# A change to a kernel

A Trainium2 kernel in raw Bass. Each change is traced through the code before it is run; then its result is given, and at the end why.

## The inputs

From the reference program:

~~~python
D_MODEL = 1024
BATCH = 1
SEQ = 256
DEPTH = 2
N_MIXERS = 2
HEAD_DIM = 64
N_HEADS = D_MODEL // HEAD_DIM
MIX_WIDTH = N_HEADS * HEAD_DIM
N_KV_A = max(1, N_HEADS // 8)
N_KV_B = max(1, N_HEADS // 4)
WINDOW = 128
MOBA_BLOCK = 256
MOBA_TOPK = 3
MOBA_Q_CHUNK = 16
ROPE_THETA = 10000.0
NORM_EPS = 1e-5
NEG = -1e30
N_LAYERS_A = (DEPTH + 1) // 2
N_LAYERS_B = DEPTH // 2
IN_A = 2 * MIX_WIDTH + 2 * N_KV_A * HEAD_DIM
IN_B = 2 * MIX_WIDTH + 2 * N_KV_B * HEAD_DIM
N_ATTN_HEADS = 8
N_KV_HEADS = 2
GQA_GROUP = N_ATTN_HEADS // N_KV_HEADS
ATTN_WIDTH = N_ATTN_HEADS * HEAD_DIM
KV_WIDTH = N_KV_HEADS * HEAD_DIM
ROPE_DIM = HEAD_DIM // 4
ROPE_THETA_2 = 500000.0
DILATED_PATTERNS = ((128, 1), (512, 4), (2048, 16))
ATTN_BLOCK = 128
SSM_HEAD_DIM = 64
SSM_HEADS = 16
SSM_INNER = SSM_HEADS * SSM_HEAD_DIM
SSM_GROUPS = 2
D_STATE = 128
CONV_WIDTH = 4
CHUNK = 128
CONV_CH = SSM_INNER + 2 * SSM_GROUPS * D_STATE
MIX_WIDTH_2 = ATTN_WIDTH + SSM_INNER
Q_END = ATTN_WIDTH
def setup_inputs(seed=0):
    out = dict(first_inputs(seed))
    for name, value in second_inputs(seed + 1).items():
        if name != "x":
            out[name + "_2"] = value
    return out
def setup_inputs(seed=0):
    import zlib
    import numpy as np
    out = dict(_drawn_inputs(seed))
    spreads = {}
    factors = {'norm_g': 4.859,
     'conv_b_2': 4.152,
     'ssm_norm_2': 2.849,
     'norm_ffn_2': 3.151,
     'final_norm_2': 2.86}
    for name, (base, spread) in spreads.items():
        noise = np.random.default_rng([zlib.crc32(name.encode()), seed]).standard_normal(out[name].shape)
        drawn = base * np.exp(spread * noise) if base else spread * noise
        out[name] = __import__('jax').numpy.asarray(drawn.astype(out[name].dtype))
    for name, factor in factors.items():
        out[name] = (out[name] * factor).astype(out[name].dtype)
    return out
~~~

## The kernel

This version passes the check below. Parts that the changes do not touch are left out, as marked.

~~~python
import math
from contextlib import ExitStack
import numpy as np
import concourse.bass as bass
from concourse import mybir
F32 = mybir.dt.float32
F32R = mybir.dt.float32r
BF16 = mybir.dt.bfloat16
I32 = mybir.dt.int32
ALU = mybir.AluOpType
ACT = mybir.ActivationFunctionType
AXX = mybir.AxisListType.X
S, D, P = 256, 1024, 128
M = S // P
KD = D // P
HD = 64
NEG = -1e30
EPS = 1e-5
SCALE = HD ** -0.5
FF = 2816
KF = FF // P
UPW = 256
NUP = FF // UPW
SSM = 1024
CONV = SSM + 512
NST = 128
SH = 16
NCT = CONV // P
RAW, SPLIT = 3, 3
SETUP_AT = 4
AHEAD = 2
CH = 8 * 272
NSCR = 4
QC = 3 * P
C_ID, C_U, C_CT = 0, P, 2 * P
C_COS, C_SIN, C_INV = C_CT + QC, C_CT + QC + 2 * HD, C_CT + QC + 4 * HD
C_KEEP = C_INV + 8
C_MASK = C_KEEP
C_SEL = C_MASK + 3 * QC + P
C_ALL = C_SEL + 32
M_SCAN, M_SEL = 3 * QC, 3 * QC + P
def constants():
    t, u = np.arange(P)[:, None], np.arange(P)[None, :]
    tiles = ((0, 0), (1, 0), (1, 1))
    delta = [t + P * q - u - P * k for q, k in tiles]
# ... lines 46 to 71 left out
class Step:
    def __init__(self, kind, i, *, loads=None, outs=None, needs=None, first=None, last=None, size=None,
                 buf=None, before=None, src=None, dst=None, k0=None, m=None, n=None, u=None, g=None, j=None,
                 t=None, q=None, bank=None, banks=None, obank=None, block=None, gain=None, added=None,
                 of=None, what=None, rstd=None, att=None, head=None, pair=None, half=None, p=None, pv=None,
                 oev=None, den=None, es=None, z=None, nkv=None, dt=None, kind_of=None, ev=None, rope=None,
                 layer=None, conv=None, soft=None, sums=None, xback=None, bback=None, state=None,
                 decay=None, mg=None):
        self.kind, self.i = kind, i
        self.loads, self.outs, self.needs, self.size = loads, outs, needs, size
        self.first, self.last = first, last
        self.buf, self.before, self.src, self.dst, self.k0 = buf, before, src, dst, k0
# ... lines 84 to 86 left out
        self.att, self.head, self.pair, self.half, self.p, self.pv = att, head, pair, half, p, pv
        self.oev, self.den, self.es, self.z = oev, den, es, z
        self.nkv, self.dt, self.kind_of, self.ev, self.rope = nkv, dt, kind_of, ev, rope
        self.layer, self.conv, self.soft, self.sums = layer, conv, soft, sums
        self.xback, self.bback, self.state, self.decay = xback, bback, state, decay
class Bank:
    def __init__(self, at, before):
        self.at, self.before, self.freed = at, before, None
class Schedule:
    def __init__(self):
        self.steps, self.count, self.blocks, self.banks = [], {}, [], []
        self.parts, self.quarters, self.gains = 0, [], []
        self.soon, self.filled, self.added, self.turned, self.oturned = [], {}, {}, {}, {}
        self.heads, self.loaded, self.mult_flips, self.plain_flips = 0, 0, 0, 0
    def step(self, kind, **of):
        s = Step(kind, self.count.get(kind, 0), **of)
        self.count[kind] = s.i + 1
        self.steps.append(s)
        return s
    def bank(self):
        n = len(self.banks)
        b = Bank(n % NSCR, self.banks[n - NSCR] if n >= NSCR else None)
        assert b.before is None or b.before.freed is not None, "a bank is taken before it is freed"
        self.banks.append(b)
        return b
    def block(self, width):
        g = len(self.blocks)
        b = {"pair": g % 2, "width": width, "before": self.blocks[g - 2] if g >= 2 else None,
             "evac": [None, None], "ready": [None, None]}
        self.blocks.append(b)
        return b
    def goes_on(self, work=()):
        if self.soon:
            self.soon.pop(0)()
        for f in work:
            f()
    def chunk(self, loads, outs, needs, first, last, beside=()):
        order = [(b, wd, ts, m) for b, wd, ts in outs for m in range(M)]
        s = self.step("chunk", loads=loads, outs=order, needs=needs, first=first, last=last,
                      size=sum(x[0] for x in loads))
        self.goes_on(beside)
        assert self.step("rest", of=s).i == s.i
        if last:
            for b, _, _, m in order[:-1]:
                self.parts += 1
                b["ready"][m] = ("part", self.parts)
            order[-1][0]["ready"][M - 1] = ("chunk_tensor", s.i + 1)
        return s
    def quarter(self, kind, **of):
        n = len(self.quarters)
        s = self.step(kind, buf=n % 2, before=self.quarters[n - 2] if n >= 2 else None, **of)
        self.quarters.append(None)
        return s
    def turn(self, src, dst, k0, m):
        b = self.bank()
        s = self.step("turn", src=src, dst=dst, k0=k0, m=m, bank=b)
        b.freed = (s, "vector")
        self.quarters[self.quarters.index(None)] = s
        return s
    def gain(self, src):
        if src is not None:
            self.loaded += 1
        g = {"src": src, "i": len(self.gains), "loaded": self.loaded, "users": [], "made": None}
        self.gains.append(g)
        return g
def attention(sc, n):
    a = sc.att
    if 2 <= n <= a["heads"] + 1:
        b = sc.bank()
        s = sc.step("flip", head=n - 2, att=a, bank=b, p=a["base"] + n - 2,
                    n=len(a["flip"]) + (sc.mult_flips if a["kind"] == "h" else sc.plain_flips))
        b.freed = (s, "vector" if a["kind"] == "h" else "scalar")
        a["flip"].append(s)
# ... lines 160 to 174 left out
def add(sc, block, n, m):
    block["evac"][m] = sc.added[n, m] = sc.step("added", n=n, m=m, block=block)
def times_gain(sc, n, m):
    gain = sc.gain_now
    s = sc.quarter("gained", n=n, m=m, gain=gain, added=sc.added.get((n, m)))
    gain["users"].append(s)
    sc.filled[n, m] = s
def turn_x(sc, n, *ms):
    for m in ms or range(M):
        sc.turned[n, m] = sc.turn(sc.filled[n, m], "x", 4 * n, m)
def squares(sc, n):
    for m in range(M):
        sc.step("square", n=n, m=m, added=sc.added.get((n, m)))
def factor(sc, what):
    a = sc.step("meansq", what=what, of=sc.count["square"])
    sc.rstd = sc.step("newton", what=what, before=a)
def norm_goes_on(sc, mid):
    def second_half():
        turn_x(sc, 1, 0)
        if not mid:
            squares(sc, 0)
    def factors():
        turn_x(sc, 1, 1)
        if mid:
            squares(sc, 0)
            squares(sc, 1)
            factor(sc, "first")
            normed_residual(sc, "mid")
            squares(sc, 0)
            squares(sc, 1)
            factor(sc, "both")
        else:
            squares(sc, 1)
            factor(sc, "h")
    sc.soon += [second_half, factors]
def normed_residual(sc, what):
    for m in range(M):
        s = sc.step("final", m=m, what=what, gain=sc.gain_now, rstd=sc.rstd)
        for n in range(2):
            sc.added[n, m] = s
def project_chunk(sc, w, cols, ks, block, first, last, beside=(), then=()):
    src = [(len(ks) * cw, (w, c0, cw, ks)) for c0, cw in cols]
    width = sum(cw for _, cw in cols)
    outs = [(block, width, [("x", k, i * width) for i, k in enumerate(ks)])]
    need = [[sc.turned[n, m] for n in range(2) if 4 * n in ks] for m in range(M)]
    sc.chunk(src, outs, need, first, last, beside)
    sc.goes_on(then)
def halves(sc, w, cols, a=(), b=(), c=()):
    blk = sc.block(sum(cw for _, cw in cols))
    project_chunk(sc, w, cols, [0, 1, 2, 3], blk, True, False, a, b)
    project_chunk(sc, w, cols, [4, 5, 6, 7], blk, False, True, c)
    return blk
def out_product(sc, w, kt, beside, mid=False):
    bs = [sc.block(512), sc.block(512)]
    c = 0
    for k0 in range(0, kt, 4):
        ks = list(range(k0, k0 + 4))
        end = k0 + 4 == kt
        for n in range(2):
            need = [[sc.oturned[k0 // 4, m]] for m in range(M)]
            def begin(n=n):
                if n == 0:
                    add(sc, bs[0], 0, 0)
                    times_gain(sc, 0, 0)
                else:
                    turn_x(sc, 0, 0)
                    add(sc, bs[1], 1, 0)
                    times_gain(sc, 1, 0)
            between, after = beside.get(c, ((), ()))
            if end:
                between = list(between) + [begin]
            sc.chunk([(4 * 512, (w, n * 512, 512, ks))],
                     [(bs[n], 512, [("o", k, i * 512) for i, k in enumerate(ks)])],
                     need, k0 == 0, end, between)
            sc.goes_on(after)
            c += 1
            if end:
                if n:
                    turn_x(sc, 0, 1)
                add(sc, bs[n], n, 1)
                times_gain(sc, n, 1)
    norm_goes_on(sc, mid)
def evacs(sc, b, kind, **of):
    for m in range(M):
        b["evac"][m] = sc.step(kind, m=m, block=b, rstd=sc.rstd, **of)
    return b["evac"][1]
def turn_keys(sc, a, kr):
    for t in range(a["nkv"] // 2):
        bk = sc.bank()
        s = sc.step("turn_k", t=t, rope=kr, bank=bk)
        bk.freed = (s, "scalar")
        a["tk"].append(s)
def turn_queries(sc, a, j, rq):
    for t in range(2):
        bk = sc.bank()
        s = sc.step("turn_q", j=j, t=t, rope=rq, bank=bk)
        bk.freed = (s, "scalar")
        a["tq"].append(s)
def fill_gates(sc, a, half, z):
    es = sc.step("sink", att=a, half=half) if a["kind"] == "a" else None
    den = sc.step("den", att=a, half=half, es=es, oev=a["oev"][4 * half + 3])
    a["gates"][half] = [sc.quarter("gate" if half and m else "pool_gate", att=a, half=half, m=m, z=z, den=den) for m in range(M)]
def turn_gates(sc, a, half, *ms):
    for m in ms or range(M):
        sc.oturned[half, m] = sc.turn(a["gates"][half][m], "o", 4 * half, m)
def new_attention(sc, which, heads, nkv):
    if sc.heads:
        count_flips(sc)
    a = sc.att = {"kind": which, "heads": heads, "nkv": nkv, "scores": [], "flip": [], "pv": [], "oev": [],
                  "base": sc.heads, "tk": [], "tq": [], "gates": {}}
    sc.heads += heads
    return a
def count_flips(sc):
    if sc.att["kind"] == "h":
        sc.mult_flips += len(sc.att["flip"])
    else:
        sc.plain_flips += len(sc.att["flip"])
def mixer_ab(sc, which, w_in, w_out, nkv, mid=False):
    kvw = nkv * HD
    a = new_attention(sc, which, 16, nkv)
    def att(*ns):
        return [lambda n=n: attention(sc, n) for n in ns]
    kv = [(D, 2 * kvw)]
    b = halves(sc, w_in, [(0, 512)])
    ev = evacs(sc, b, "ev_q", j=0, kind_of=which)
    rq0 = sc.step("pool_rope" if nkv > 2 else "rope_q", j=0, kind_of=which, ev=ev)
    if nkv == 2:
        b = sc.block(2 * kvw)
        project_chunk(sc, w_in, kv, list(range(KD)), b, True, True)
    else:
        b = halves(sc, w_in, kv)
    ev = evacs(sc, b, "ev_kv", nkv=nkv, dt=None)
    kr = sc.step("rope_k", nkv=nkv, kind_of=which, ev=ev)
    if sc.heads == 16:
        bk = sc.bank()
        s = sc.step("taps", bank=bk)
        bk.freed = (s, "scalar")
    b = halves(sc, w_in, [(512, 512)], (), [lambda: turn_queries(sc, a, 0, rq0)], [lambda: turn_keys(sc, a, kr)])
    ev = evacs(sc, b, "ev_q", j=1, kind_of=which)
    rq1 = sc.step("pool_rope", j=1, kind_of=which, ev=ev)
    sc.goes_on(att(0))
    def queries():
        turn_queries(sc, a, 1, rq1)
        if mid:
            sc.step("mid_load", before=a["tq"][-1])
    b = halves(sc, w_in, [(D + 2 * kvw, 512)], att(1, 2), att(3, 4), [queries] + att(5, 6))
    za = evacs(sc, b, "ev_z", j=0, kind_of=which)
    sc.goes_on(att(7, 8))
    if mid:
        sc.gain_now = sc.gain(None)
        sc.gain_now["made"] = sc.step("mid_gain")
    b = halves(sc, w_in, [(D + 2 * kvw + 512, 512)], att(9, 10) + [lambda: fill_gates(sc, a, 0, za)], att(11, 12),
               att(13, 14))
    zb = evacs(sc, b, "ev_z", j=1, kind_of=which)
    sc.goes_on([lambda: turn_gates(sc, a, 0)] + att(15, 16))
    out_product(sc, w_out, KD, {
        0: (att(17, 18) + [lambda: fill_gates(sc, a, 1, zb)], ()),
        1: ([lambda: turn_gates(sc, a, 1, 0)], [lambda: turn_gates(sc, a, 1, 1)])}, mid)
def hybrid(sc, layer, w, last_gain):
    a = new_attention(sc, "h", 8, 2)
    w_in, q0, kv0, z0, x0, dt0 = w["in"], 0, 512, 768, 1792, 3328
    scan = {}
    def att(*ns):
        return [lambda n=n: attention(sc, n) for n in ns]
    def conv(j, u):
        bk = sc.bank()
        s = sc.step("conv", j=j, u=u, bank=bk, ev=scan["ev", j], layer=layer,
                    conv=scan["silu", j - 1] if j else None)
        bk.freed = (s, "vector")
        scan["conv", j] = s
    def conv_silu(j):
        scan["silu", j] = sc.step("conv_silu", j=j, layer=layer, conv=scan["conv", j])
    def evac_x(b, j):
        scan["ev", j] = evacs(sc, b, "ev_x", j=j, conv=scan["conv", j - 1] if j else None)
    def back(j):
        b1, b2 = sc.bank(), sc.bank()
        s = sc.step("xback", j=j, banks=(b1, b2), conv=scan["silu", j + 1], sums=scan["sums"])
        b1.freed = b2.freed = (s, "scalar")
        scan["xback", j] = s
    def bback():
        b1, b2 = sc.bank(), sc.bank()
        s = sc.step("bback", banks=(b1, b2), conv=scan["silu", 0])
        b1.freed = b2.freed = (s, "scalar")
        scan["bback"] = s
    def sums():
        bk = sc.bank()
        scan["sums"] = sc.step("sums", bank=bk, before=scan["soft3"])
        bk.freed = (scan["sums"], "vector")
    def decay(g, m, i):
        bk = sc.bank()
        s = sc.step("decay", q=i, mg=(m, g), bank=bk, sums=scan["sums"], bback=scan["bback"])
        bk.freed = (s, "scalar")
        scan["decay", g, m, i] = s
    def state(g):
        bk = sc.bank()
        s = sc.step("state", g=g, bank=bk, xback=scan["xback", g], bback=scan["bback"])
        bk.freed = (s, "scalar")
        scan["state", g] = s
    def scanned(g, m):
        yb = sc.bank()
        for i in range(2):
            last = sc.step("diag", q=i, m=m, g=g, bank=yb, decay=scan["decay", g, m, i], xback=scan["xback", g])
        ob = None
        if m == 1:
            ob = sc.bank()
            last = sc.step("off", g=g, bank=ob, state=scan["state", g])
        y = sc.step("join", m=m, g=g, bank=yb, obank=ob, last=last, z=scan["z", g], xback=scan["xback", g])
        yb.freed = (y, "vector")
        if ob:
            ob.freed = (y, "vector")
    def group_norm(g):
        ra = sc.step("meansq", what="y", g=g, of=sc.count["join"])
        rb = sc.step("newton", what="y", g=g, before=ra)
        scan["y", g] = []
        for m in range(M):
            s = sc.quarter("ynorm", m=m, g=g, rstd=rb, gain=scan["gain"])
            scan["gain"]["users"].append(s)
            scan["y", g].append(s)
    def turn_y(g, *ms):
        for m in ms or range(M):
            sc.oturned[1 + g, m] = sc.turn(scan["y", g][m], "o", 4 + 4 * g, m)
    def do(f, *x):
        return [lambda: f(*x)]
    b = halves(sc, w_in, [(q0, 512)])
    ev = evacs(sc, b, "ev_q", j=0, kind_of="h")
    rq = sc.step("rope_q", j=0, kind_of="h", ev=ev)
    b = sc.block(272)
    project_chunk(sc, w_in, [(kv0, 256), (dt0, 16)], list(range(8)), b, True, True)
    ev = evacs(sc, b, "ev_kv", nkv=2, dt=layer)
    kr = sc.step("rope_k", nkv=2, kind_of="h", ev=ev)
    def soft(n):
        before = scan.get(f"soft{n - 1}")
        scan[f"soft{n}"] = sc.step(f"soft{n}", layer=layer, ev=ev, before=before)
    b = halves(sc, w_in, [(x0 + SSM, 512)], do(turn_queries, sc, a, 0, rq) + do(soft, 1),
               do(turn_keys, sc, a, kr) + do(soft, 2), att(0) + do(soft, 3))
    evac_x(b, 0)
    sc.goes_on(att(1))
    b = halves(sc, w_in, [(x0, 512)], att(2) + do(sums), do(conv, 0, 0) + att(3), att(4) + do(conv, 0, 1))
    evac_x(b, 1)
    sc.goes_on(att(5) + do(conv_silu, 0))
    b = halves(sc, w_in, [(x0 + 512, 512)], att(6), do(conv, 1, 0) + att(7), att(8) + do(conv, 1, 1))
    evac_x(b, 2)
    sc.goes_on(att(9) + do(conv_silu, 1))
    scan["gain"] = sc.gain(("ssm_norm", layer))
    b = halves(sc, w_in, [(z0, 512)], att(10) + do(fill_gates, sc, a, 0, None), do(conv, 2, 0) + do(bback),
               do(back, 0) + do(conv, 2, 1))
    scan["z", 0] = evacs(sc, b, "ev_z", j=0, kind_of="h")
    sc.goes_on(do(conv_silu, 2) + do(turn_gates, sc, a, 0))
    b = halves(sc, w_in, [(z0 + 512, 512)], do(decay, 0, 0, 0) + do(decay, 0, 0, 1) + do(state, 0),
               do(back, 1) + do(scanned, 0, 0), do(decay, 0, 1, 0) + do(decay, 0, 1, 1))
    scan["z", 1] = evacs(sc, b, "ev_z", j=1, kind_of="h")
    sc.goes_on(do(scanned, 0, 1) + do(group_norm, 0))
    def next_gain():
        sc.gain_now = sc.gain(("norm_ffn", layer))
    out_product(sc, w["out"], 12, {
        0: (do(decay, 1, 0, 0) + do(state, 1), do(decay, 1, 0, 1)),
        1: (do(scanned, 1, 0) + do(turn_y, 0, 0), do(turn_y, 0, 1) + do(decay, 1, 1, 0) + do(decay, 1, 1, 1)),
        2: (do(scanned, 1, 1) + do(group_norm, 1) + do(next_gain), ()),
        3: (do(turn_y, 1, 0), do(turn_y, 1, 1))})
    pend = None
    hturn = []
    for u in range(NUP):
        b = sc.block(2 * UPW)
        for half in range(2):
            ks = list(range(4 * half, 4 * half + 4))
            sc.chunk([(4 * UPW, (w["gate"], u * UPW, UPW, ks)), (4 * UPW, (w["up"], u * UPW, UPW, ks))],
                     [(b, 2 * UPW, [("x", k, i * 2 * UPW) for i, k in enumerate(ks)])],
                     [[sc.turned[half, m]] for m in range(M)], half == 0, half == 1)
            sc.goes_on()
            if half == 0 and pend is not None:
                hturn.append(sc.turn(pend, "h", 2 * pend.u, 0))
                pend = None
        pend = sc.quarter("ev_up", u=u, block=b, rstd=sc.rstd)
        b["evac"] = [pend, pend]
    sc.gain_now = sc.gain(last_gain)
# ... lines 450 to 453 left out
        def first_block_ends():
            for m in range(M):
                add(sc, b0, 0, m)
            for m in range(M):
                if layer == 0:
                    times_gain(sc, 0, m)
# ... lines 460 to 463 left out
    if layer == 0:
        add(sc, b1, 1, 0)
        turn_x(sc, 0)
        add(sc, b1, 1, 1)
        for m in range(M):
            times_gain(sc, 1, m)
        norm_goes_on(sc, False)
    else:
        squares(sc, 0)
        for m in range(M):
            add(sc, b1, 1, m)
        squares(sc, 1)
        factor(sc, "h")
        normed_residual(sc, "end")
def build_schedule(w):
    sc = Schedule()
    sc.gain_now = sc.gain(("norm_g", 0))
    for m in range(M):
        times_gain(sc, 0, m)
    turn_x(sc, 0)
    sc.step("begin")
    for m in range(M):
        times_gain(sc, 1, m)
    turn_x(sc, 1)
    sc.soon += [lambda: squares(sc, 0), lambda: (squares(sc, 1), factor(sc, "h"))]
    sc.gain_now = sc.gain(("norm_g", 1))
    mixer_ab(sc, "a", w["in_a"], w["out0"], 2)
    mixer_ab(sc, "b", w["in_b"], w["out1"], 4, True)
    hybrid(sc, 0, w["h"][0], ("norm_mix", 1))
    hybrid(sc, 1, w["h"][1], ("final", 0))
    return sc
def due(s):
    if s.kind == "begin":
        return [(0, 0), (0, 1)]
    if s.i < 2:
        return {("chunk", 0): [(1, 0), (1, 1)], ("rest", 0): [(2, 0)],
                ("chunk", 1): [(2, 1), (3, 0)], ("rest", 1): [(3, 1)]}[s.kind, s.i]
    return [(s.i + AHEAD, 0 if s.kind == "chunk" else 1)]
def half_of(c, half):
    return slice(half * c.size // 2, (half + 1) * c.size // 2)
PARTS = {
# ... lines 505 to 511 left out
    "soft1": ("vector", "scalar"), "soft2": ("vector", "scalar"), "soft3": ("vector",),
    "sums": ("tensor", "vector", "scalar"), "conv": ("tensor", "scalar", "vector"), "conv_silu": ("scalar",),
    "bback": ("tensor", "scalar"), "xback": ("tensor", "scalar", "gpsimd"), "state": ("tensor", "scalar"),
    "decay": ("tensor", "scalar", "vector"), "diag": ("tensor",), "off": ("tensor",),
    "join": ("vector", "scalar"), "ynorm": ("vector",), "final": ("vector",),
}
def build(nc, t):
    def w3(ap):
        return ap.rearrange("(k p) n -> p k n", p=P)
# ... lines 521 to 523 left out
    sc = build_schedule(w)
# ... lines 525 to 528 left out
    def at(name, shape, dt, where=None):
        size = math.prod(shape[1:]) * (2 if dt == BF16 else 4)
        size = -(-size // 32) * 32
        if where is None:
            where = place[0]
            place[0] += size
        else:
            at.end = max(at.end, where + size)
        return nc.alloc_sbuf_tensor_at(name, shape, dt, offset=where), where + size
    def keep(name, shape, dt=F32):
        return at(name, shape, dt)[0]
# ... lines 540 to 583 left out
    def plan(tag, hybrid_):
        b = {}
        p = [base]
        def put(name, shape, dt=F32, where=None):
            x, e = at(f"{tag}_{name}", shape, dt, p[0] if where is None else where)
            b[name + "_at"] = (p[0] if where is None else where)
            if where is None:
                p[0] = e
            b[name] = x
            return e
# ... lines 594 to 610 left out
        put("q", [P, M, heads * HD])
        if not hybrid_:
            put("pool_rot1", [P, 512])
            put("pool_rot2", [P, 512])
# ... lines 615 to 643 left out
    turns, _ = at("trig_stage3", [P, M, 2, 8], F32, e)
    mid_rows = [at(f"mid_row{i}", [P, D], F32, A["q_at"] + 4 * D * i)[0] for i in range(2)]
    assert max(place[0], at.end) <= 229344, (place[0], at.end)
    psum = [nc.alloc_psum_tensor(f"bank{i}", [P, 512], F32) for i in range(8)]
    sem = {}
    for kind, who in PARTS.items():
        for e in who:
            sem[kind, e] = nc.alloc_semaphore(f"{kind}_{e}")
    raw_in = [nc.alloc_semaphore(f"raw_in{i}") for i in range(RAW)]
    part_done = nc.alloc_semaphore("part_done")
    x_in = nc.alloc_semaphore("x_in")
    const_in = nc.alloc_semaphore("const_in")
    masks_in = nc.alloc_semaphore("masks_in")
    sinks_in = nc.alloc_semaphore("sinks_in")
    small_in = nc.alloc_semaphore("small_in")
    mid_in = nc.alloc_semaphore("mid_in")
    x_first = nc.alloc_semaphore("x_first")
    gain_in = nc.alloc_semaphore("gain_in")
    setup_dve = nc.alloc_semaphore("setup_vector")
    setup_act = nc.alloc_semaphore("setup_scalar")
    out_done = nc.alloc_semaphore("out_done")
    chain = {e: nc.alloc_semaphore(f"chain_{e}") for e in ("vector", "scalar", "gpsimd")}
    links = {"vector": 0, "scalar": 0, "gpsimd": 0}
    def ended(eng, step, who):
        eng.wait_ge(sem[step.kind, who], step.i + 1)
    def freed(eng, bank):
        if bank.before is not None:
            step, who = bank.before.freed
            if step.kind == "flip":
                eng.wait_ge(sem["flip", who], step.n + 1)
            else:
                ended(eng, step, who)
        return psum[4 + bank.at]
    def ready(eng, block, m):
        name, v = block["ready"][m]
        eng.wait_ge(part_done if name == "part" else sem["chunk", "tensor"], v)
        return psum[2 * block["pair"] + m]
    def link(eng, who, ins):
        links[who] += 1
        ins.then_inc(chain[who], 1)
        eng.wait_ge(chain[who], links[who])
    def norm_parts(s):
        if s.what == "y":
            g = slice(2 * s.g, 2 * s.g + 2)
            return rmy[:, 0, g], rmy[:, 1, g], rmy[:, 2, g], newt[:, 1 + s.g, :]
        return sumsq, rms[:, 0, :], rms[:, 2 if s.what == "first" else 1, :], newt[:, 0, :]
    def spread(ap, shape):
        return ap.broadcast_to(shape)
    arrived, total = {}, [0] * RAW
    for c in chunks:
        total[c.i % RAW] += 16 * len(c.loads)
        arrived[c.i] = total[c.i % RAW]
    NSMALL = 6
    program = ExitStack()
    blk = program.enter_context(nc.Block())
    @blk.sync
    def _(sp):
        with nc.allow_non_contiguous_dma("small rows and weights by columns"):
            x = t["x"][0].rearrange("(m p) d -> p m d", p=P)
            sp.dma_start(cst[:, 0:P], t["cst"][:, 0:P]).then_inc(const_in, 16)
            sp.dma_start(h[:, :, 0:512], x[:, :, 0:512]).then_inc(x_first, 16)
            def load(c):
                slot = raw[c.i % RAW]
                if c.i >= RAW:
                    sp.wait_ge(sem["chunk", "vector"], 2 * (c.i - RAW + 1))
                off = 0
                for n, (size, (wt, c0, cw, ks)) in enumerate(c.loads):
                    src = wt[:, ks[0]:ks[-1] + 1, c0:c0 + cw]
                    if len(c.loads) == 1:
                        dst = slot[:, 0:size].rearrange("p (k n) -> p k n", n=cw)
                    else:
                        full = c.size // len(ks)
                        dst = slot[:, 0:c.size].rearrange("p (k n) -> p k n", n=full)[:, :, off:off + cw]
                        off += cw
                    sp.dma_start(dst, src).then_inc(raw_in[c.i % RAW], 16)
            load(chunks[0])
            sp.dma_start(h[:, :, 512:D], x[:, :, 512:D]).then_inc(x_in, 16)
            load(chunks[1])
            load(chunks[2])
            for s in sc.steps:
                if s.kind == "chunk" and s.i + RAW < len(chunks):
                    load(chunks[s.i + RAW])
            for i in range(M):
                sp.wait_ge(sem["final", "vector"], M + i + 1)
                sp.dma_start(t["out"][0, i * P:(i + 1) * P, :], h[:, i, :]).then_inc(out_done, 16)
            sp.wait_ge(out_done, 16 * M)
    @blk.tensor
    def _(pe):
        def transpose(out, in_):
            return nc.tensor.transpose(out, in_, ident)
        pe.wait_ge(const_in, 16)
        for s in sc.steps:
            if s.kind in ("chunk", "rest"):
# ... lines 737 to 742 left out
                r = c.i % SPLIT
                per = len(c.outs) // 2
                for n, (b, wd, ts, m) in enumerate(c.outs[half * per:(half + 1) * per]):
                    if c.first and b["before"]:
                        e = b["before"]["evac"][m]
                        ended(pe, e, "vector" if e.kind in ("added", "ev_up") else "scalar")
                    bank = psum[2 * b["pair"] + m]
                    for i, (name, k, off) in enumerate(ts):
                        if half == 0 and n == 0 and 2 * i == len(ts):
                            pe.wait_ge(sem["chunk", "vector"], 2 * c.i + 2)
                        still = [x[:, k, m * P:(m + 1) * P] for x in src[name]]
                        for j, (a, mv) in enumerate(((0, hi), (0, lo), (1, hi))):
                            last = nc.tensor.matmul(
                                bank[:, 0:wd], still[a], mv[r][:, off:off + wd],
                                start=c.first and i == 0 and j == 0,
                                stop=c.last and i == len(ts) - 1 and j == 2)
                    if c.last and (half == 0 or n < per - 1):
                        last.then_inc(part_done, 1)
# ... lines 761 to 775 left out
            elif s.kind == "turn_k":
                B = A if s.rope.kind_of != "h" else Hb
# ... lines 778 to 784 left out
            elif s.kind == "turn_q":
                B = A if s.rope.kind_of != "h" else Hb
# ... lines 787 to 793 left out
            elif s.kind == "scores":
                a, hd = s.att, s.head
                B = Hb if a["kind"] == "h" else A
# ... lines 797 to 807 left out
            elif s.kind == "flip":
                a = s.att
                B = Hb if a["kind"] == "h" else A
# ... lines 811 to 816 left out
            elif s.kind == "pv":
                a, hd = s.att, s.head
                B = Hb if a["kind"] == "h" else A
# ... lines 820 to 837 left out
            elif s.kind == "conv":
                ended(pe, s.ev, "scalar")
                bank = freed(pe, s.bank)
                for i in range(2):
                    for m in range(M):
                        c0 = (2 * s.u + i) * P
                        last = transpose(bank[:, (2 * i + m) * P:(2 * i + m + 1) * P], Hb["xin"][:, m, c0:c0 + P])
                last.then_inc(sem["conv", "tensor"], 1)
            elif s.kind == "bback":
                ended(pe, s.conv, "scalar")
                ct = Hb["cT"]
                bank = freed(pe, s.banks[0])
                for m in range(M):
                    for g in range(2):
                        c0 = (2 * m + g) * P
                        nc.tensor.matmul(bank[:, c0:c0 + P], ct[:, 8 + g, m * P:(m + 1) * P],
                                         ct[:, 10 + g, m * P:(m + 1) * P], start=True, stop=True)
                bank = freed(pe, s.banks[1])
                for g in range(2):
                    last = transpose(bank[:, g * P:(g + 1) * P], ct[:, 8 + g, 0:P])
                last.then_inc(sem["bback", "tensor"], 1)
            elif s.kind == "xback":
                ended(pe, s.conv, "scalar")
                for m in range(M):
                    bank = freed(pe, s.banks[m])
# ... lines 863 to 865 left out
            elif s.kind == "state":
                ended(pe, s.xback, "gpsimd")
                ended(pe, s.bback, "scalar")
                bank = freed(pe, s.bank)
                nc.tensor.matmul(bank[:, :], Hb["bt"][:, s.g, :], Hb["xgd"][:, s.g * 512:(s.g + 1) * 512],
# ... lines 871 to 882 left out
            elif s.kind == "diag":
                ended(pe, s.decay, "vector")
                ended(pe, s.xback, "gpsimd")
                bank = freed(pe, s.bank) if s.i % 2 == 0 else psum[4 + s.bank.at]
                for i in range(4):
                    hh = 8 * s.g + 4 * (s.q % 2) + i
                    c0 = (4 * (s.q % 2) + i) * HD
                    last = nc.tensor.matmul(bank[:, c0:c0 + HD], Hb[f"MT{s.decay.i % 2}"][:, i, :],
                                            Hb["xg"][:, s.m, hh * HD:(hh + 1) * HD], start=True, stop=True)
                last.then_inc(sem["diag", "tensor"], 1)
            elif s.kind == "off":
                ended(pe, s.state, "scalar")
                bank = freed(pe, s.bank)
                nc.tensor.matmul(bank[:, :], Hb["cT"][:, 10 + s.g, P:S], Hb["st"][:, s.g * 512:(s.g + 1) * 512],
                                 start=True, stop=True).then_inc(sem["off", "tensor"], 1)
    @blk.scalar
    def _(act):
        def split(c, half):
            if half == 0:
                act.wait_ge(raw_in[c.i % RAW], arrived[c.i])
            if half == 0 and c.i >= SPLIT:
                act.wait_ge(sem["chunk", "tensor"], c.i - SPLIT + 1)
            cols = half_of(c, half)
            nc.scalar.activation(hi[c.i % SPLIT][:, cols], raw[c.i % RAW][:, cols], ACT.Copy)\
              .then_inc(sem["chunk", "scalar"], 1)
        def done(ins, s):
            ins.then_inc(sem[s.kind, "scalar"], 1)
        def load_small():
            act.dma_start(cst[:, P:C_KEEP], t["cst"][:, P:C_KEEP]).then_inc(const_in, 16)
            act.dma_start(sinks[:, 0, :], t["sinks_a"][0].partition_broadcast(P)).then_inc(sinks_in, 16)
            with nc.allow_non_contiguous_dma("a column of positions"):
                act.dma_start(posi[:, :], t["positions_2"][0].rearrange("(m p) -> p m", p=P)).then_inc(small_in, 16)
            for n, name in enumerate(("dt_bias_2", "a_log_2", "d_skip_2")):
                act.dma_start(small[:, :, n, :], t[name].partition_broadcast(P)).then_inc(small_in, 16)
            act.dma_start(stage[:, :], t["cst"][:, C_KEEP:C_ALL]).then_inc(masks_in, 16)
            act.dma_start(taps_in[0:8 * NCT, :], t["conv_w_2"].rearrange("l t (c p) -> (l t c) p", p=P))\
               .then_inc(small_in, 16)
            act.dma_start(taps_in[8 * NCT:10 * NCT, :], t["conv_b_2"].rearrange("l (c p) -> (l c) p", p=P))\
               .then_inc(small_in, 16)
        junked = []
        def square_sum(x, out, s):
            if junked:
                ended(act, junked[-1], "scalar")
            done(nc.scalar.activation(junk[:, :], x, ACT.Square, accum_out=out), s)
            junked.append(s)
        for s in sc.steps:
            if s.kind in ("begin", "chunk", "rest"):
                if s.kind == "rest" and s.i == 0:
                    load_small()
                if s.kind == "chunk" and s.i == SETUP_AT:
                    act.wait_ge(setup_dve, 2)
                    nc.scalar.activation(sine[:, :, :, :], angle[:, :, :, :], ACT.Sin).then_inc(setup_act, 1)
                    nc.scalar.activation(small[:, :, 1, :], small[:, :, 1, :], ACT.Exp).then_inc(setup_act, 1)
                for i, half in due(s):
                    if i < len(chunks):
                        split(chunks[i], half)
            elif s.kind == "turn":
                act.wait_ge(sem["turn", "tensor"], s.i + 1)
                bank = psum[4 + s.bank.at]
                if s.dst == "h":
                    out = hT[0][:, s.k0:s.k0 + 2, :].rearrange("p k t -> p (k t)")
                    done(nc.scalar.activation(out, bank[:, :], ACT.Copy), s)
                else:
                    dst = (xT if s.dst == "x" else oT)[0]
                    done(nc.scalar.activation(dst[:, s.k0:s.k0 + 4, s.m * P:(s.m + 1) * P],
                                              bank[:, :].rearrange("p (k t) -> p k t", k=4), ACT.Copy), s)
            elif s.kind == "square":
                if s.added is not None:
                    ended(act, s.added, "vector")
                elif s.m == 0:
                    act.wait_ge(x_in if s.n else x_first, 16)
                square_sum(h[:, s.m, s.n * 512:(s.n + 1) * 512], sumsq[:, 2 * s.m + s.n:2 * s.m + s.n + 1], s)
            elif s.kind == "ev_kv":
                ended(act, s.rstd, "vector")
                bank = ready(act, s.block, s.m)
                B = Hb if s.dt is not None else A
                rs = rms[:, 1, s.m:s.m + 1]
                kw = s.nkv * HD
                nc.scalar.activation(B["k"][:, s.m, 0:s.nkv, :], bank[:, 0:kw].rearrange("p (g d) -> p g d", d=HD),
                                     ACT.Copy, scale=rs)
                if s.dt is not None:
                    nc.scalar.activation(B["dtr"][:, s.m, :], bank[:, 256:272], ACT.Copy, scale=rs)
                done(nc.scalar.activation(B["v1"][:, s.m, 0:s.nkv, 0:HD],
                                          bank[:, kw:2 * kw].rearrange("p (g d) -> p g d", d=HD),
                                          ACT.Copy, scale=rs), s)
            elif s.kind == "ev_q":
# ... lines 969 to 972 left out
                B = Hb if s.kind_of == "h" else A
                done(nc.scalar.activation(B["q"][:, s.m, s.j * 512:(s.j + 1) * 512], bank[:, :], ACT.Copy,
                                          scale=rms[:, 1, s.m:s.m + 1]), s)
            elif s.kind == "ev_z":
                bank = ready(act, s.block, s.m)
                B = Hb if s.kind_of == "h" else A
                done(nc.scalar.activation(B["z"][:, s.m, s.j * 512:(s.j + 1) * 512], bank[:, :], ACT.Silu,
                                          scale=rms[:, 1, s.m:s.m + 1]), s)
            elif s.kind == "ev_x":
                bank = ready(act, s.block, s.m)
                if s.conv is not None:
                    ended(act, s.conv, "tensor")
                done(nc.scalar.activation(Hb["xin"][:, s.m, :], bank[:, :], ACT.Copy,
                                          scale=rms[:, 1, s.m:s.m + 1]), s)
# ... lines 987 to 998 left out
            elif s.kind == "turn_k":
                B = A if s.rope.kind_of != "h" else Hb
# ... lines 1001 to 1003 left out
            elif s.kind == "turn_q":
                B = A if s.rope.kind_of != "h" else Hb
# ... lines 1006 to 1009 left out
            elif s.kind == "scores":
                a, hd = s.att, s.head
                B = Hb if a["kind"] == "h" else A
# ... lines 1013 to 1024 left out
            elif s.kind == "oev":
                a = s.att
                B = Hb if a["kind"] == "h" else A
# ... lines 1028 to 1045 left out
            elif s.kind == "conv":
                if s.i == 0:
                    act.wait_ge(sem["taps", "scalar"], 1)
                act.wait_ge(sem["conv", "tensor"], s.i + 1)
                if s.conv is not None:
                    ended(act, s.conv, "scalar")
# ... lines 1052 to 1063 left out
            elif s.kind == "bback":
                act.wait_ge(sem["bback", "tensor"], s.i + 1)
                nc.scalar.activation(Hb["cb"][:, :, :, :].rearrange("p m g l -> p (m g l)"),
                                     psum[4 + s.banks[0].at][:, :], ACT.Copy)
# ... lines 1068 to 1093 left out
    def _(pool):
        def row(name, layer):
            whole = {"final": t["final_norm_2"], "final_g": t["final_g"]}
            return (whole[name] if name in whole else gain_rows[name][layer]).partition_broadcast(P)
        def load_gain(g):
            if g["i"]:
                ended(pool, sc.gains[g["i"] - 1]["users"][-1], "vector")
            pool.dma_start(gains[:, :], row(*g["src"])).then_inc(gain_in, 16)
# ... lines 1102 to 1105 left out
        after = {id(sc.gains[g["i"] - 1]["users"][-1]): g for g in sc.gains[1:] if g["src"] is not None}
        for s in sc.steps:
# ... lines 1108 to 1134 left out
            if s.kind == "pool_gate":
                B = Hb if s.att["kind"] == "h" else A
# ... lines 1137 to 1165 left out
    def _(dve):
        tt, ts, stt = nc.vector.tensor_tensor, nc.vector.tensor_scalar, nc.vector.scalar_tensor_tensor
        def chained(ins):
            link(dve, "vector", ins)
        def split(c, half):
            dve.wait_ge(sem["chunk", "scalar"], 2 * c.i + half + 1)
            r, cols = c.i % SPLIT, half_of(c, half)
            tt(lo[r][:, cols], raw[c.i % RAW][:, cols], hi[r][:, cols].bitcast(F32), ALU.subtract)\
              .then_inc(sem["chunk", "vector"], 1)
        def done(ins, s):
            ins.then_inc(sem[s.kind, "vector"], 1)
        def rope(x, cos, sin, t1, t2, half):
            tt(t1, x, cos, ALU.mult)
            tt(t2[..., 0:half], x[..., half:2 * half], sin[..., 0:half], ALU.mult)
            chained(tt(t2[..., half:2 * half], x[..., 0:half], sin[..., half:2 * half], ALU.mult))
            return tt(x, t1, t2, ALU.add)
        rotated = [None]
        def rotate(B, x, m, n, kind):
# ... lines 1184 to 1187 left out
            else:
                cos = spread(cst[:, C_COS + m * HD:C_COS + (m + 1) * HD].unsqueeze(1), [P, n, HD])
                sin = spread(cst[:, C_SIN + m * HD:C_SIN + (m + 1) * HD].unsqueeze(1), [P, n, HD])
                wd, half = HD, HD // 2
            if rotated[0] is not None:
                ended(dve, rotated[0], "vector")
                rotated[0] = None
# ... lines 1195 to 1197 left out
        def set_up():
            dve.wait_ge(const_in, 32)
            dve.wait_ge(masks_in, 16)
            dve.wait_ge(sinks_in, 16)
            nc.vector.memset(ones[:, :], 1.0)
            ts(sinks[:, 1, :], sinks[:, 0, :], -1.0, None, ALU.mult)
            nc.vector.tensor_copy(identb[:, :], ident)
            chained(nc.vector.tensor_copy(masks[:, :], stage[:, :]))
            nc.vector.memset(A["v1"][:, :, :, :], 1.0).then_inc(setup_dve, 1)
# ... lines 1207 to 1217 left out
                last = ts(turns[:, :, f, :], angle[:, :, f, :], 1.0 / two_pi, 0.25 * (1 - f), ALU.mult, ALU.add)
            chained(last)
            chained(ts(turns[:, :, :, :], turns[:, :, :, :], 12582912.0, None, ALU.add))
            chained(ts(turns[:, :, :, :], turns[:, :, :, :], 12582912.0, None, ALU.subtract))
            for c in (c1, c2, two_pi - c1 - c2):
                chained(stt(angle[:, :, :, :], turns[:, :, :, :], -c, angle[:, :, :, :], ALU.mult, ALU.add))
            chained(ts(angle[:, :, 0, :], angle[:, :, 0, :], math.pi / 2, None, ALU.add))
            lim = float(np.nextafter(np.float32(math.pi), np.float32(0)))
            ts(angle[:, :, :, :], angle[:, :, :, :], lim, -lim, ALU.min, ALU.max).then_inc(setup_dve, 1)
        def tables():
            dve.wait_ge(setup_act, 2)
            for f, sign in enumerate((1.0, -1.0)):
                ts(trig[:, :, f, 0:8], sine[:, :, f, :], sign, None, ALU.mult)
                ts(trig[:, :, f, 8:16], sine[:, :, f, :], 1.0, None, ALU.mult)
            chained(ts(small[:, :, 1, :], small[:, :, 1, :], -1.0, None, ALU.mult))
        dve.wait_ge(x_first, 16)
        for s in sc.steps:
            if s.kind in ("begin", "chunk", "rest"):
                if s.kind == "rest" and s.i == 1:
                    set_up()
                if s.kind == "chunk" and s.i == SETUP_AT:
                    angles()
                if s.kind == "chunk" and s.i == SETUP_AT + 1:
                    tables()
                for i, half in due(s):
                    if i < len(chunks):
                        split(chunks[i], half)
            elif s.kind == "mid_gain":
                dve.wait_ge(mid_in, 32)
                done(tt(gains[:, :], mid_rows[0][:, :], mid_rows[1][:, :], ALU.mult), s)
            elif s.kind == "gained":
                if s.gain["made"]:
                    ended(dve, s.gain["made"], "vector")
                else:
                    dve.wait_ge(gain_in, 16 * s.gain["loaded"])
                if s.i == 2:
                    dve.wait_ge(x_in, 16)
                if s.added is not None:
                    ended(dve, s.added, "vector")
                if s.before is not None:
                    ended(dve, s.before, "tensor")
                c = slice(s.n * 512, (s.n + 1) * 512)
                done(tt(quarter[s.buf][:, :], h[:, s.m, c], gains[:, c], ALU.mult), s)
            elif s.kind == "turn":
                dve.wait_ge(sem["turn", "scalar"], s.i + 1)
                bank = psum[4 + s.bank.at]
                if s.dst == "h":
                    a, b = (x[:, s.k0:s.k0 + 2, :].rearrange("p k t -> p (k t)") for x in hT)
                    done(tt(b, bank[:, :], a.bitcast(F32), ALU.subtract), s)
                else:
                    a, b = (x[:, s.k0:s.k0 + 4, s.m * P:(s.m + 1) * P] for x in (xT if s.dst == "x" else oT))
                    done(tt(b, bank[:, :].rearrange("p (k t) -> p k t", k=4), a.bitcast(F32), ALU.subtract), s)
            elif s.kind == "meansq":
# ... lines 1271 to 1294 left out
            elif s.kind == "ev_up":
                dve.wait_ge(sem["ev_up", "scalar"], s.i + 1)
                if s.before is not None:
                    ended(dve, s.before, "tensor")
                for m in range(M):
# ... lines 1300 to 1302 left out
            elif s.kind == "rope_k":
                B = Hb if s.kind_of == "h" else A
# ... lines 1305 to 1313 left out
            elif s.kind == "rope_q":
                B = Hb if s.kind_of == "h" else A
# ... lines 1316 to 1342 left out
            elif s.kind == "den":
                B = Hb if s.att["kind"] == "h" else A
# ... lines 1345 to 1352 left out
            elif s.kind == "gate":
                B = Hb if s.att["kind"] == "h" else A
# ... lines 1355 to 1405 left out
            elif s.kind == "conv":
                dve.wait_ge(sem["conv", "scalar"], s.i + 1)
                cw, bank = convw[:, s.layer, :, :], psum[4 + s.bank.at]
                for tap in range(1, 4):
# ... lines 1410 to 1461 left out
_INS = ["x", "norm_g", "w_in_a", "sinks_a", "w_in_b", "w_out", "positions_2", "norm_mix_2", "w_in_2", "conv_w_2",
        "conv_b_2", "dt_bias_2", "a_log_2", "d_skip_2", "ssm_norm_2", "w_out_2", "norm_ffn_2", "w_gate_2",
        "w_up_2", "w_down_2", "final_norm_2", "final_g"]
def kernel(**inputs):
# ... lines 1466 to 1469 left out
    for name in _INS:
        a = np.ascontiguousarray(inputs[name])
        arrays[f"in_{name}"] = a
        t[name] = nc.dram_tensor(f"in_{name}", a.shape, mybir.dt.from_np(a.dtype), kind="ExternalInput").ap()
    c = constants()
    arrays["in_cst"] = c
    t["cst"] = nc.dram_tensor("in_cst", c.shape, F32, kind="ExternalInput").ap()
    t["out"] = nc.dram_tensor("out", (1, S, D), F32, kind="ExternalOutput").ap()
# ... lines 1478 to 1481 left out
~~~

## The check

Each version is built for the chip and then run in the instruction-level simulator with its race detector on. The run must end, and the outputs must be finite and agree with the reference within bounds. A version can fail by a data race, a semaphore race, a deadlock, NaN or inf, wrong values, a read of memory that it has not written, or a refusal by the build. The simulator fills memory that was never written with NaN and refuses most reads of bytes that still belong to an earlier tile. The race detector takes semaphore waits and drains, with what follows from them, as order. Queue order serves between TensorE's matmuls and transposes, except in the row-tile case below; on another engine it does not order a compute instruction's write after an earlier compute instruction's read, whatever the distance. It also counts as data races, when nothing orders them, two engines on one PSUM bank and 32-partition quadrant, reads included; two matmuls from different row tiles of one tiling mode into one bank and quadrant; and two Pool instructions in which different Q7 cores both read or both write the same 16 partitions, the cores being counted from each operand's start partition. A wait on an engine's compute instruction covers its earlier compute instructions. Most reads of SBUF or PSUM bytes last written under another tensor's name are refused, padding included.

## Change 1, to the kernel above

~~~diff
--- before.py
+++ after.py
@@ -27,7 +27,7 @@
 SH = 16
 NCT = CONV // P
 RAW, SPLIT = 3, 3
-SETUP_AT = 4
+SETUP_AT = 15
 AHEAD = 2
 CH = 8 * 272
 NSCR = 4
@@ -191,14 +191,13 @@
 def norm_goes_on(sc, mid):
     def second_half():
         turn_x(sc, 1, 0)
-        if not mid:
-            squares(sc, 0)
+        squares(sc, 0)
+        if mid:
+            squares(sc, 1)
+            factor(sc, "first")
     def factors():
         turn_x(sc, 1, 1)
         if mid:
-            squares(sc, 0)
-            squares(sc, 1)
-            factor(sc, "first")
             normed_residual(sc, "mid")
             squares(sc, 0)
             squares(sc, 1)
@@ -324,11 +323,11 @@
         sc.gain_now = sc.gain(None)
         sc.gain_now["made"] = sc.step("mid_gain")
     b = halves(sc, w_in, [(D + 2 * kvw + 512, 512)], att(9, 10) + [lambda: fill_gates(sc, a, 0, za)], att(11, 12),
-               att(13, 14))
+               att(13, 14, 15))
     zb = evacs(sc, b, "ev_z", j=1, kind_of=which)
-    sc.goes_on([lambda: turn_gates(sc, a, 0)] + att(15, 16))
+    sc.goes_on([lambda: turn_gates(sc, a, 0)] + att(16, 17))
     out_product(sc, w_out, KD, {
-        0: (att(17, 18) + [lambda: fill_gates(sc, a, 1, zb)], ()),
+        0: (att(18) + [lambda: fill_gates(sc, a, 1, zb)], ()),
         1: ([lambda: turn_gates(sc, a, 1, 0)], [lambda: turn_gates(sc, a, 1, 1)])}, mid)
 def hybrid(sc, layer, w, last_gain):
     a = new_attention(sc, "h", 8, 2)
@@ -411,12 +410,12 @@
     sc.goes_on(att(1))
     b = halves(sc, w_in, [(x0, 512)], att(2) + do(sums), do(conv, 0, 0) + att(3), att(4) + do(conv, 0, 1))
     evac_x(b, 1)
-    sc.goes_on(att(5) + do(conv_silu, 0))
-    b = halves(sc, w_in, [(x0 + 512, 512)], att(6), do(conv, 1, 0) + att(7), att(8) + do(conv, 1, 1))
+    sc.goes_on(att(5))
+    b = halves(sc, w_in, [(x0 + 512, 512)], do(conv_silu, 0) + att(6), do(conv, 1, 0) + att(7), att(8) + do(conv, 1, 1))
     evac_x(b, 2)
-    sc.goes_on(att(9) + do(conv_silu, 1))
+    sc.goes_on(att(9))
     scan["gain"] = sc.gain(("ssm_norm", layer))
-    b = halves(sc, w_in, [(z0, 512)], att(10) + do(fill_gates, sc, a, 0, None), do(conv, 2, 0) + do(bback),
+    b = halves(sc, w_in, [(z0, 512)], do(conv_silu, 1) + att(10) + do(fill_gates, sc, a, 0, None), do(conv, 2, 0) + do(bback),
                do(back, 0) + do(conv, 2, 1))
     scan["z", 0] = evacs(sc, b, "ev_z", j=0, kind_of="h")
     sc.goes_on(do(conv_silu, 2) + do(turn_gates, sc, a, 0))
@@ -484,8 +483,7 @@
     sc.step("begin")
     for m in range(M):
         times_gain(sc, 1, m)
-    turn_x(sc, 1)
-    sc.soon += [lambda: squares(sc, 0), lambda: (squares(sc, 1), factor(sc, "h"))]
+    sc.soon += [lambda: (turn_x(sc, 1), squares(sc, 0)), lambda: (squares(sc, 1), factor(sc, "h"))]
     sc.gain_now = sc.gain(("norm_g", 1))
     mixer_ab(sc, "a", w["in_a"], w["out0"], 2)
     mixer_ab(sc, "b", w["in_b"], w["out1"], 4, True)
@@ -691,7 +689,7 @@
         return ap.broadcast_to(shape)
     arrived, total = {}, [0] * RAW
     for c in chunks:
-        total[c.i % RAW] += 16 * len(c.loads)
+        total[c.i % RAW] += 16 * (2 if c.i == 0 else len(c.loads))
         arrived[c.i] = total[c.i % RAW]
     NSMALL = 6
     program = ExitStack()
@@ -701,12 +699,20 @@
         with nc.allow_non_contiguous_dma("small rows and weights by columns"):
             x = t["x"][0].rearrange("(m p) d -> p m d", p=P)
             sp.dma_start(cst[:, 0:P], t["cst"][:, 0:P]).then_inc(const_in, 16)
-            sp.dma_start(h[:, :, 0:512], x[:, :, 0:512]).then_inc(x_first, 16)
+            for m in range(M):
+                sp.dma_start(h[:, m, 0:512], x[:, m, 0:512]).then_inc(x_first, 16)
             def load(c):
                 slot = raw[c.i % RAW]
                 if c.i >= RAW:
                     sp.wait_ge(sem["chunk", "vector"], 2 * (c.i - RAW + 1))
                 off = 0
+                if c.i == 0:
+                    _, (wt, c0, cw, ks) = c.loads[0]
+                    for half in range(2):
+                        dst = slot[:, half_of(c, half)].rearrange("p (k n) -> p k n", n=cw)
+                        n = len(ks) // 2
+                        sp.dma_start(dst, wt[:, n * half:n * (half + 1), c0:c0 + cw]).then_inc(raw_in[0], 16)
+                    return
                 for n, (size, (wt, c0, cw, ks)) in enumerate(c.loads):
                     src = wt[:, ks[0]:ks[-1] + 1, c0:c0 + cw]
                     if len(c.loads) == 1:
@@ -898,7 +904,9 @@
     @blk.scalar
     def _(act):
         def split(c, half):
-            if half == 0:
+            if c.i == 0:
+                act.wait_ge(raw_in[0], 16 * (half + 1))
+            elif half == 0:
                 act.wait_ge(raw_in[c.i % RAW], arrived[c.i])
             if half == 0 and c.i >= SPLIT:
                 act.wait_ge(sem["chunk", "tensor"], c.i - SPLIT + 1)
@@ -950,7 +958,7 @@
                 if s.added is not None:
                     ended(act, s.added, "vector")
                 elif s.m == 0:
-                    act.wait_ge(x_in if s.n else x_first, 16)
+                    act.wait_ge(x_in if s.n else x_first, 16 * (M - s.n))
                 square_sum(h[:, s.m, s.n * 512:(s.n + 1) * 512], sumsq[:, 2 * s.m + s.n:2 * s.m + s.n + 1], s)
             elif s.kind == "ev_kv":
                 ended(act, s.rstd, "vector")
@@ -1230,7 +1238,6 @@
                 ts(trig[:, :, f, 0:8], sine[:, :, f, :], sign, None, ALU.mult)
                 ts(trig[:, :, f, 8:16], sine[:, :, f, :], 1.0, None, ALU.mult)
             chained(ts(small[:, :, 1, :], small[:, :, 1, :], -1.0, None, ALU.mult))
-        dve.wait_ge(x_first, 16)
         for s in sc.steps:
             if s.kind in ("begin", "chunk", "rest"):
                 if s.kind == "rest" and s.i == 1:
@@ -1250,7 +1257,9 @@
                     ended(dve, s.gain["made"], "vector")
                 else:
                     dve.wait_ge(gain_in, 16 * s.gain["loaded"])
-                if s.i == 2:
+                if s.i < M:
+                    dve.wait_ge(x_first, 16 * (s.i + 1))
+                elif s.i == M:
                     dve.wait_ge(x_in, 16)
                 if s.added is not None:
                     ended(dve, s.added, "vector")
~~~

### Trace

**Step 1. Hunks in order.**
- `SETUP_AT` 4 to 15: moves `angles()`, the Sin/Exp pair and `tables()`; semaphores `setup_vector`, `setup_scalar`.
- `norm_goes_on`: with `mid`, both squares and `factor(sc, "first")` move from `factors` to `second_half`; `sumsq`, `rms`, `h`.
- `mixer_ab`: attention stages 15 and 17 issue one place earlier; scratch banks.
- `hybrid`: `conv_silu` 0 and 1 issue one place later.
- `build_schedule`: `turn_x(sc, 1)` moves into `soon`.
- `total`: chunk 0 counts 32.
- `sync`: the first half of `x` becomes two DMAs on `x_first`; chunk 0 becomes two DMAs on `raw_in[0]`.
- Scalar `split`: chunk 0 waits `16 * (half + 1)`.
- `square`: waits `16 * (M - s.n)`.
- Vector: the opening `x_first` wait goes; `gained` 0 and 1 wait 16 and 32.

**Step 2. SETUP_AT.** Chunk numbers: mixer a takes 0,1 (q0), 2 (kv), 3,4 (q1), 5..8 (z), 9..12 (out product). Mixer b takes 13,14 (q0) and 15,16 (kv). So `angles()` runs on VectorE at chunk 15 and `tables()` at chunk 16. Does ScalarE wait on something later than itself? Its `act.wait_ge(setup_dve, 2)` at chunk 15 needs the memset of `set_up` at rest 1 and the end of `angles` at chunk 15; `dve.wait_ge(setup_act, 2)` comes at chunk 16. No cycle is visible. `trig` belongs to the hybrid, whose chunks come after mixer b. The turns buffer, `at("trig_stage3", ..., e)`, is an overlay whose position `e`, like the body of `angles`, is left out; what it aliases at chunk 15 cannot be settled.

**Step 3. Mid norm.** Do squares of `n=1` issue before their adds? `norm_goes_on` is called at the end of `out_product`, after `add(sc, bs[n], n, 1)` for both n, and the closures pop at the following chunk. `square` carries `ended(act, s.added, "vector")`. `factor` records `of=sc.count["square"]`, taken after four squares in the new place too. `final` "mid" still follows `newton` and precedes the second set of squares. The `gained` reads of `h` precede the newton steps in VectorE's stream, and the order of `final`'s writes after them is unchanged in kind. The turn of (1,1) is still scheduled in `factors`, ahead of the second chunk's `need`.

**Step 4. Attention and conv_silu.** Stages 0..18 are still called once each in ascending order: 13,14,15 then 16,17 then 18. `fill_gates(sc, a, 1, zb)` still follows 18. Stage 16's partner `turn_gates(sc, a, 0)` still follows `fill_gates` half 0. The body of `attention` is partly left out. For the convolution, `conv(1, 0)` reads `scan["silu", 0]`; `do(conv_silu, 0)` is now in the `beside` of that first chunk, and `conv(1, 0)` is in its `then`, so the key exists. Likewise `conv_silu(1)` precedes `conv(2, 0)`, and `back(0)` needs `silu` 1, already set. `bback` needs `silu` 0. The keys hold.

**Step 5. turn_x(1) in soon.** Chunk 0 has `ks` 0..3, so `4 * n in ks` selects n=0 only. Its `goes_on` then creates turns (1,0) and (1,1) before chunk 1 looks them up. Quarter buffers: `gained` 2 has `before = quarters[0]`, already filled by `turn_x(sc, 0)`. On PE the turns now follow chunk 0's first half, which waits on splits made at `begin`; VectorE's `gained` 2 and 3 wait on turns 0 and 1, issued earlier. No cycle.

**Step 6. Chunk 0 shapes.** Size is 4*512 = 2048. `half_of` gives 0:1024 and 1024:2048; each is viewed as k=2, n=512, and the sources are `wt[:, 0:2]` and `wt[:, 2:4]`. Shapes match and all 2048 columns get written. `total[0]` becomes 32, so chunk 3's threshold of 48 agrees with the increments.

**Step 7. Can the wait for 16 on `x_first` be met by the wrong DMA?** SP issues, with no wait between:
`for m in range(M): sp.dma_start(h[:, m, 0:512], x[:, m, 0:512]).then_inc(x_first, 16)`.
Both transfers are in flight together and both raise `x_first`, to 32 in all. `gained` 0 does `dve.wait_ge(x_first, 16 * (s.i + 1))`, that is 16, then reads `h[:, 0, 0:512]`. The Trainium skill (DMA page) says that each of up to 16 engines posts its own +1, that completion is not FIFO per issuing engine, and that two in-flight DMAs sharing one semaphore let a wait on the first's count pass early. For instance 10 increments from m=0 and 6 from m=1 make 16 while part of `h[:, 0]` is stale. Nothing else on VectorE covers it: the hunk deletes `dve.wait_ge(x_first, 16)`, and `gain_in` concerns `gains`. Different increments can meet this wait.

**Step 8. The same question for `raw_in[0]`.** Two DMAs, each `.then_inc(raw_in[0], 16)`, go out back to back. ScalarE's `act.wait_ge(raw_in[0], 16 * (half + 1))` at half 0 wants 16 and then reads `raw[0][:, 0:1024]`. Increments of the second transfer can fill that count too. The half 1 wait of 32 is full and sound.

**Step 9. Do the older shared semaphores show the same form?** `const_in` also has a wait of 16 on PE with a second increment later. That second DMA is issued by ScalarE at rest 0, after its `turn` waits on `sem["turn", "tensor"]`, and those turns follow PE's own `pe.wait_ge(const_in, 16)`; the second increment is thus ordered after the wait. `gain_in` reloads only after `ended(pool, ... ["users"][-1], "vector")`, itself past the earlier wait. Later `raw_in` loads wait on `sem["chunk", "vector"]`, downstream of the previous threshold, and multi-load chunks wait for their total. `mid_in` waits for 32. These are ordered or wait for a total; the two new waits of 16 are neither.

**Step 10. Remaining waits.** `square` n=0 at m=0 waits `16 * 2` = 32 on `x_first`, the full total, and m=1 follows it on ScalarE. `square` n=1 waits 16 on `x_in`, which has one DMA. `gained` 1 waits 32, and `gained` 2 waits `x_in` 16. These thresholds are totals and reachable.

**Step 11. Weighing.** No cycle or shape fault was found in the printed lines; the setup overlay stays open. Two partial-count waits stand: `x_first >= 16` at `gained` 0 and `raw_in[0] >= 16` at chunk 0's first split, each with two unordered DMAs raising the semaphore. They are at the very start of the program and exist on every schedule. The forecast is a semaphore race, met first at one of these waits, ahead of any data race that follows from the early pass.

Verdict before the run: it fails with a semaphore race (chance of passing: 9 in 100).

### Result

The version failed with a semaphore race.

~~~text
SemaphoreRace: DVE (I-7800) waits for semaphore $179 x_first >= 16, which can be met by SP (I-158) (incremented it to 16) and also by SP (I-159) (incremented it to 32): on hardware the wait may pass after either.
~~~

## Trying a fix

Step 7 found it: I-158 and I-159 are the two `x` DMAs that raise `x_first` ($179) to 16 and 32, and I-7800 is VectorE's wait for 16. Each partial wait, step 8's `raw_in[0]` included, needs a semaphore raised by its own DMA alone.

~~~diff
--- before.py
+++ after.py
@@ -657,4 +657,6 @@
     mid_in = nc.alloc_semaphore("mid_in")
     x_first = nc.alloc_semaphore("x_first")
+    x_rows = [x_first, nc.alloc_semaphore("x_second")]
+    raw_halves = [raw_in[0], nc.alloc_semaphore("raw_second")]
     gain_in = nc.alloc_semaphore("gain_in")
     setup_dve = nc.alloc_semaphore("setup_vector")
@@ -690,5 +692,5 @@
     arrived, total = {}, [0] * RAW
     for c in chunks:
-        total[c.i % RAW] += 16 * (2 if c.i == 0 else len(c.loads))
+        total[c.i % RAW] += 16 * len(c.loads)
         arrived[c.i] = total[c.i % RAW]
     NSMALL = 6
@@ -701,5 +703,5 @@
             sp.dma_start(cst[:, 0:P], t["cst"][:, 0:P]).then_inc(const_in, 16)
             for m in range(M):
-                sp.dma_start(h[:, m, 0:512], x[:, m, 0:512]).then_inc(x_first, 16)
+                sp.dma_start(h[:, m, 0:512], x[:, m, 0:512]).then_inc(x_rows[m], 16)
             def load(c):
                 slot = raw[c.i % RAW]
@@ -712,5 +714,5 @@
                         dst = slot[:, half_of(c, half)].rearrange("p (k n) -> p k n", n=cw)
                         n = len(ks) // 2
-                        sp.dma_start(dst, wt[:, n * half:n * (half + 1), c0:c0 + cw]).then_inc(raw_in[0], 16)
+                        sp.dma_start(dst, wt[:, n * half:n * (half + 1), c0:c0 + cw]).then_inc(raw_halves[half], 16)
                     return
                 for n, (size, (wt, c0, cw, ks)) in enumerate(c.loads):
@@ -906,5 +908,5 @@
         def split(c, half):
             if c.i == 0:
-                act.wait_ge(raw_in[0], 16 * (half + 1))
+                act.wait_ge(raw_halves[half], 16)
             elif half == 0:
                 act.wait_ge(raw_in[c.i % RAW], arrived[c.i])
@@ -958,6 +960,8 @@
                 if s.added is not None:
                     ended(act, s.added, "vector")
+                elif s.n == 0:
+                    act.wait_ge(x_rows[s.m], 16)
                 elif s.m == 0:
-                    act.wait_ge(x_in if s.n else x_first, 16 * (M - s.n))
+                    act.wait_ge(x_in, 16)
                 square_sum(h[:, s.m, s.n * 512:(s.n + 1) * 512], sumsq[:, 2 * s.m + s.n:2 * s.m + s.n + 1], s)
             elif s.kind == "ev_kv":
@@ -1259,5 +1263,5 @@
                     dve.wait_ge(gain_in, 16 * s.gain["loaded"])
                 if s.i < M:
-                    dve.wait_ge(x_first, 16 * (s.i + 1))
+                    dve.wait_ge(x_rows[s.i], 16)
                 elif s.i == M:
                     dve.wait_ge(x_in, 16)
~~~

Every early wait now asks for the whole count of one DMA. Chunk 0 leaves 16 on `raw_in[0]`, so chunk 3's threshold is 32, and its load still follows both splits of chunk 0. Two more semaphores are allocated, which should fit. The main risk is a fault hidden so far: the setup buffers, whose overlay is left out, are now used at chunks 15 and 16. A pass is likelier than not. Chance of passing: 77 in 100.

The patched version passed the check.

The pass confirms that the patched version is clean for the checker; it was not run on a chip. The patch cures the fault: no two of the four transfers share a semaphore, and each reader waits for the full 16 of its own transfer. That a semaphore must be raised by one DMA alone, as written before the run, is too strict: the loads of chunk 3 and later chunks also raise `raw_in[0]`, but SP issues them only after `sem["chunk", "vector"]` shows that chunk 0 has been split, and so after the wait for 16. It gives up no overlap and keeps both split loads. The `raw_in[0]` hunks had no failing message of their own and were not tested alone. The hidden fault feared in the setup buffers did not show.

## Why change 1 failed

The rule comes from the message, and the Trainium skill's DMA page supports it: completion is not FIFO, so where two DMAs in flight share a semaphore, a count below their sum does not show which one has landed. A chip could therefore read stale data too; that is not run. Before the change one DMA carried columns 0 to 511 of `x` for both m and one carried chunk 0, so 16 was the full count at each wait.

The trace in hindsight. The forecast was right. Step 7 decided it, with the very semaphore and wait value of the message. The `raw_in[0]` fault of step 8 follows from the same rule, but the message does not report it. The patched version keeps `SETUP_AT = 15` and the moved steps, so for the checker it settles step 2's open doubt about the overlay and about `angles`, whose last lines are in fact printed, and step 4's reliance on the partly left-out `attention`.

To carry over. When one DMA is split into several that raise the same semaphore with no wait between them, check every wait below the combined total: such a wait does not show which transfer landed, so give each its own semaphore, wait for the full sum, or order the transfer that the wait does not count after the wait or after the increments that it counts.
